# A change to a kernel

A Trainium2 kernel in raw Bass. Each change is traced through the code before it is run; then its result is given, and at the end why.

## The inputs

From the reference program:

~~~python
D_MODEL = 1024
BATCH = 1
SEQ = 256
DEPTH = 1
MEM_LEN = 256
EPS = 1e-6
M_HEADS = 4
M_DV = D_MODEL // 8
M_DQK = M_DV // 2
M_CONV = 4
M_CHUNK = 64
A_HEADS = 8
A_KV_HEADS = 2
A_DH = 64
WINDOW = 128
A_BLOCK = 128
X_HEADS = 4
X_DH = D_MODEL // X_HEADS
P_HEADS = 8
P_NKEYS = 128
P_EXPERTS = P_NKEYS * P_NKEYS
P_KEY_DIM = 128
P_TOPK = 16
P_TOKEN_BLOCK = 128
IN_SIZES = (M_HEADS * M_DQK, M_HEADS * M_DQK, M_HEADS * M_DV, M_HEADS * M_DV, M_HEADS, M_HEADS,
            A_HEADS * A_DH, A_KV_HEADS * A_DH, A_KV_HEADS * A_DH)
P_IN = sum(IN_SIZES)
MIX_WIDTH = M_HEADS * M_DV + A_HEADS * A_DH
PLE_DIM = 256
GLA_HEADS = 4
GLA_DK = D_MODEL // 8
GLA_DV = D_MODEL // 4
GLA_GATE_RANK = 16
GLA_GATE_TAU = 16.0
GLA_CHUNK = 64
MOBA_HEADS = 8
MOBA_DH = D_MODEL // 8
MOBA_BLOCK = 256
MOBA_TOPK = 3
MOBA_QCHUNK = 32
D_FF = 4 * D_MODEL
N_IN = sum(IN_SPLITS)
_drawn_inputs = setup_inputs
def setup_inputs(seed=0):
    out = dict(first_inputs(seed))
    for name, value in second_inputs(seed + 1).items():
        if name != "x":
            out[name + "_2"] = value
    return out
def setup_inputs(seed=0):
    import zlib
    import numpy as np
    out = dict(_drawn_inputs(seed))
    spreads = {}
    factors = {'g_mix': 3.775,
     'conv_b': 5.956,
     'b_igate': 200.0,
     'g_mhead': 7.543,
     'sinks': 6.415,
     'g_cross': 8.0,
     'g_mem': 8.0,
     'g_ffn': 8.0,
     'w_pq': 3.794,
     'sub_keys1': 3.843,
     'sub_keys2': 3.874,
     'expert_down': 4.24,
     'expert_up': 3.765,
     'g_final': 2.697,
     'norm_mix_2': 3.126,
     'gla_gate_b_2': 7.831,
     'gla_out_norm_2': 7.355,
     'moba_q_norm_2': 8.0,
     'moba_k_norm_2': 8.0,
     'norm_ple_2': 200.0,
     'norm_mlp_2': 8.0,
     'p_2': 6.369,
     'w_ple_gate_2': 8.0,
     'w_ple_2': 6.352}
    for name, (base, spread) in spreads.items():
        noise = np.random.default_rng([zlib.crc32(name.encode()), seed]).standard_normal(out[name].shape)
        drawn = base * np.exp(spread * noise) if base else spread * noise
        out[name] = __import__('jax').numpy.asarray(drawn.astype(out[name].dtype))
    for name, factor in factors.items():
        out[name] = (out[name] * factor).astype(out[name].dtype)
    return out
~~~

## The kernel

This version passes the check below. Parts that the changes do not touch are left out, as marked.

~~~python
from contextlib import ExitStack
import numpy as np
import concourse.bass as bass
from concourse import mybir
F32 = mybir.dt.float32
F32R = mybir.dt.float32r
I32 = mybir.dt.int32
U32 = mybir.dt.uint32
ALU = mybir.AluOpType
ACT = mybir.ActivationFunctionType
AX = mybir.AxisListType.X
EPS = 1e-6
NEG = -1e30
RING = 3
NHL = 3
NG = 8
TILES = [("akv", 1, "f"), ("qk", 1, "f"), ("aq", 1, "f"), ("mv", 1, "t"), ("mo", 1, "t"), ("wo1", 2, "t"), ("xq", 2, "f"),
# ... lines 18 to 20 left out
FIRST = {}
_n = 0
for _name, _c, _ in TILES:
    FIRST[_name] = _n
# ... lines 25 to 35 stand in the diff
NUM = {key: n for n, key in enumerate(HALVES)}
CROSS = [("q", 0), ("q", 1), ("S", 0), ("q", 2), ("S", 1), ("q", 3), ("S", 2), ("T", 0), ("S", 3), ("T", 1), ("V", 0),
         ("T", 2), ("V", 1), ("T", 3), ("V", 2), ("V", 3)]
LAST = [(0, 0, 0, 512), (0, 1, 0, 512), (1, 0, 0, 512), (1, 1, 0, 256), (1, 1, 256, 256)]
# ... lines 40 to 43 left out
    def __init__(self, sem, keys, by=1):
        dict.__init__(self)
        self.sem = sem
# ... lines 47 to 49 left out
def program(nc, A, out):
    ctx = ExitStack()
    with ctx:
        def sb(name, shape, dt=F32):
            return ctx.enter_context(nc.sbuf_tensor(name, shape, dt))
        def count(name, keys, by=1):
            return Count(ctx.enter_context(nc.semaphore(name)), keys, by)
        def landed(name):
            return (ctx.enter_context(nc.semaphore(name)), 16)
        ring = sb("ring", [128, RING, 2048])
        X = sb("X", [128, 2, 1024])
        XTT = sb("XT", [128, 2, 8, 256], F32R)
        XT = [XTT[:, z, :, :] for z in range(2)]
        HL = [[sb(f"hl{i}{z}", [128, 2048], F32R) for z in range(2)] for i in range(NHL)]
        with ExitStack() as plain:
# ... lines 65 to 70 stand in the diff
        M1 = sb("M1", [128, 256])
        DD = sb("DD", [128, 256])
        CT = sb("CT", [128, 128])
        sel = sb("sel", [4, 4, 128])
# ... lines 75 to 84 left out
        gb2 = sb("gb2", [128, 4])
        bqk = sb("bqk", [128, 2])
# ... lines 87 to 101 left out
        def pair(t):
            return t[:, :].rearrange("p (a d) -> p a d", a=2)
# ... lines 104 to 117 left out
        mem = pair(Bf[0])
# ... lines 119 to 153 left out
        gw2 = Bf[9][0:16, 1024:1536]
# ... lines 155 to 161 left out
        gv = pair(Bf[4])
        gr = pair(Bf[6])
# ... lines 164 to 169 left out
        oN = pair(Bf[7])
# ... lines 171 to 176 left out
        tmp = pair(Bf[8])
        yR = [feat(Br[j]) for j in (2, 3)]
# ... lines 179 to 187 stand in the diff
        for n in range(len(HALVES)):
            spot = {LAST_XO: "a", FIRST_PQ: "b"}.get(n, (n if n < LAST_XO else n - 2) % NHL)
# ... lines 190 to 195 stand in the diff
        for j in range(4):
            norm["bn", j] = (col(8), col(8), col(8))
# ... lines 198 to 202 left out
        xmx_, xsm = ([col(2) for _ in range(4)] for _ in range(2))
        fin = [(col(2), col(2), col(2), col(2), col(1)) for _ in range(2)]
# ... lines 205 to 214 stand in the diff
        hi = count("hi", range(len(HALVES)))
# ... lines 216 to 223 stand in the diff
        NORMS = ["x", "mem", "hm", "h1", ("h2", 0), ("h2", 1), ("final", 0), ("final", 1), ("bn", 0)]
        NORMS += [("o", j) for j in range(4)] + [("bn", j) for j in range(1, 4)] + ["x3", "x4"]
# ... lines 226 to 276 left out
        pws = count("pws", [(tb, h) for tb in range(2) for h in range(2)])
        pgs = count("pgs", LAST)
# ... lines 279 to 316 left out
        was = count("was", [(k, tb) for k in range(2) for tb in range(2)])
# ... lines 318 to 326 left out
        GROUPS = []
        def layer_groups(name, k, by):
            GROUPS.extend(((name, k, h), by(h)) for h in range(2))
# ... lines 330 to 352 left out
        layer_groups("xv", 0, lambda tb: xvs[0, tb])
# ... lines 354 to 365 left out
        layer_groups("xv", 1, lambda tb: xvs[1, tb])
# ... lines 367 to 370 left out
        GROUPS += [(("h2T", 0, 0), lo_part["h2", 0, 0]), (("xo", 0, 1), res["xo", 0, 1])]
        GROUPS += [(("h2T", 0, 1), lo_part["h2", 0, 1]), (("pq", 0, 0), qsum[0]), (("sc", 0, 0), scs[0, 0])]
        GROUPS += [(("xo", 1, 1), res["xo", 1, 1])] + [(("h2T", 1, k), lo_part["h2", 1, k]) for k in range(2)]
        GROUPS += [(("pq", 0, 1), qhs[0]), (("sc", 0, 1), scs[0, 1])]
# ... lines 375 to 380 stand in the diff
        GROUPS += [(("gv", 0, 1), gvs[0, 1]), ("lr", glrs[0]), (("gv", 1, 1), gvs[1, 1])]
        GROUPS += [(("z", hp), zs[hp]) for hp in range(2)]
        layer_groups("gq", 0, lambda h: gqs[h])
        layer_groups("gk", 0, lambda h: gks[h])
        layer_groups("gr", 0, lambda tb: grs[0, tb])
        GROUPS += [("AT", ats[0])]
        layer_groups("bq", 0, lambda tb: qns[0, tb])
        GROUPS += [(("klT", tb), klts[tb]) for tb in range(2)]
        GROUPS += [(("SA", n, hp), sas[n, hp]) for hp in range(2) for n in range(2)]
        layer_groups("gr", 1, lambda tb: grs[1, tb])
# ... lines 391 to 421 left out
        layer_groups("wo2", 1, lambda tb: res["wo2", 1, tb])
        GROUPS += [(("x3T", j), lo_part["x3", j]) for j in range(4)]
        for k in range(8):
            GROUPS += [(("up", k, h, c), usum[k, h]) for h in range(2) for c in range(2)]
# ... lines 426 to 434 stand in the diff
            FIXED.update({("h2T", tb, 0): 0, ("h2T", tb, 1): 1, ("pq", 0, tb): 2, ("sc", 0, tb): 3})
        FIXED.update({("xk", 1, 1): 5, ("hmT", 0): 5, ("hmT", 1): 2})
        for i in range(8):
            FIXED.update({("sS", i): 7 if i == 1 else i % 2, ("sT", i): 2 + i % 2, ("sV", i // 2): 4 + i // 2 % 2})
# ... lines 439 to 444 stand in the diff
        FIXED.update({("oT2", j): (2, 3, 0, 1)[j] for j in range(4)})
        for i, (name, k) in enumerate((("ga", 0), ("gb", 0), ("ga", 1), ("gb", 1), ("wa", 0), ("wa", 1))):
            FIXED.update({(name, k, tb): (2 * (i % 2) if i else 6) + tb for tb in range(2)})
        for h in range(8):
            FIXED.update({("mS", h): 4 + h % 2, ("mPT", h): 6, ("mV", h // 2): 7})
        for tb in range(2):
# ... lines 451 to 472 left out
        assert len(BANK) == len(GROUPS)
# ... lines 474 to 479 stand in the diff
        USED = {}
        def t_marks(name, k, h):
            n = NUM[name, k, h]
            MARKS.extend([(name, k, 0), (name, k, 1)] if h else [("used", n)])
# ... lines 484 to 488 left out
        USED[0] = "akv"
# ... lines 490 to 543 left out
        for h in range(8):
            for tb in range(2):
                for n in range(8):
                    i = 32 * h + 16 * tb + 2 * n
                    MARKS += [("ex", i), ("ex", i + 1)]
                    if (h, tb, n) in ASKED:
                        MARKS += [("pq", ASKED[h, tb, n])]
# ... lines 551 to 556 stand in the diff
        MARKS += [("gv", 0, 0), ("x2T", 1, 0), ("x2T", 1, 1), ("used", n), ("gv", 0, 1), "lr", ("used", n + 2), ("z", 0),
                  ("z", 1), ("gv", 1, 0), ("gv", 1, 1)]
        USED.update({n: ("used", n), n + 1: ("gv", 0, 1), n + 2: ("used", n + 2), n + 3: ("gv", 1, 1)})
        for name in ("gq", "gk"):
# ... lines 561 to 606 left out
        for k in range(8):
            for h in range(2):
                n = NUM["dn", k, h]
                if k == 7 and h:
# ... lines 611 to 618 stand in the diff
        MARKS += [("used", NUM["pg", 1, 0]), ("pg", 1, 0), ("pg", 1, 1), ("pg", 1, 2)]
        pe = count("pe", MARKS)
        def ps_of(key):
            return banks[BANK[key][0]]
        block = ctx.enter_context(nc.Block())
        @block.sync
        def _(e):
# ... lines 626 to 637 stand in the diff
                e.dma_start(out[tb * 128:tb * 128 + 128, c], SG[:, tb, c]).then_inc(outs.sem, 16)
            e.wait_ge(*outs[4])
        @block.gpsimd
        def _(e):
# ... lines 642 to 676 left out
            for i in range(256):
# ... lines 678 to 684 left out
                if i == 6:
                    e.wait_ge(*pe["pq", 0, 1])
# ... lines 687 to 696 left out
        def _(e):
            told, begun = [0], [0]
            def mark(ins, key):
                assert MARKS[told[0]] == key, (MARKS[told[0]], key)
                told[0] += 1
                return ins.then_inc(pe.sem)
            def bank(key):
                assert GROUPS[begun[0]][0] == key, (GROUPS[begun[0]][0], key)
                begun[0] += 1
                b, freed = BANK[key]
                if freed is not None:
                    e.wait_ge(*freed)
                return banks[b]
            def prod(ps, lhs, rhs, ks, start=True, stop=True, need=None):
                ks = list(ks)
                for g in range(0, len(ks), 4):
                    for a, b in TERMS:
                        for k in ks[g:g + 4]:
                            if need is not None and (a, b) == (0, 0) and (k % 2 == 0 or k == ks[0]):
                                e.wait_ge(*need[k // 2])
                            m = e.matmul(ps, lhs(a, k), rhs(b, k), start=start and (a, b, k) == (0, 0, ks[0]),
                                         stop=stop and (a, b, k) == (1, 0, ks[-1]))
                return m
            def f_half(name, k, h, src, need=None, key=None):
                n = NUM[name, k, h]
                e.wait_ge(*lo[n])
# ... lines 723 to 728 left out
            def wide_half(name, k, h, need=None):
                n = NUM[name, k, h]
                e.wait_ge(*lo[n])
# ... lines 732 to 742 left out
            def t_half(name, k, h, src, need=None):
                n = NUM[name, k, h]
                e.wait_ge(*lo[n])
                w = [p[:, :].rearrange("p (k n) -> p k n", k=4) for p in PARTS[n]]
                pss = [bank((name, k, tb)) if h == 0 else ps_of((name, k, tb)) for tb in range(2)]
                for tb in range(2):
                    m = prod(pss[tb][:, :], lambda a, k: src[a][:, k, tb * 128:tb * 128 + 128],
                             lambda b, k: w[b][:, k % 4, :], range(4 * h, 4 * h + 4), h == 0, h == 1,
                             need if tb == 0 else None)
                    if h == 1:
                        mark(m, (name, k, tb))
                if h == 0:
                    mark(m, ("used", n))
            def t_block(name, k, h, tb, src, need=None):
                n = NUM[name, k, h]
                e.wait_ge(*lo[n])
                w = [p[:, :].rearrange("p (k n) -> p k n", k=4) for p in PARTS[n]]
                ps = bank((name, k, tb)) if h == 0 else ps_of((name, k, tb))
                return prod(ps[:, :], lambda a, k: src[a][:, k, tb * 128:tb * 128 + 128],
                            lambda b, k: w[b][:, k % 4, :], range(4 * h, 4 * h + 4), h == 0, h == 1, need)
# ... lines 763 to 788 left out
            xt = [lo_part["x", j] for j in range(4)]
            e.wait_ge(*lo[0])
# ... lines 791 to 955 left out
            e.wait_ge(*lo[FIRST_PQ])
            wq = [p[:, :].rearrange("p (k n) -> p k n", k=8) for p in PARTS[FIRST_PQ]]
            ps = bank(("pq", 0, 0))
            for c in range(2):
                y = ps[:, c * 256:c * 256 + 256].rearrange("p (z t) -> p z t", z=2)
                for k in range(8):
                    if c == 0 and k % 4 == 0:
                        e.wait_ge(*lo_part["h2", 0, k // 4])
# ... lines 964 to 967 left out
            e.wait_ge(*at["sk"])
# ... lines 969 to 974 left out
            for k in range(2):
                e.wait_ge(*lo_part["h2", 1, k])
# ... lines 977 to 982 left out
            def piece(h, j):
                n, c, k0 = NUM["pq", h // 2, h % 2], j // 2, 4 * (j % 2)
                e.wait_ge(*lo[n])
# ... lines 986 to 991 left out
            def scores(h):
                ps = bank(("sc", h))
                e.wait_ge(*qhs[h])
                for tb in range(2):
                    for c in range(2):
# ... lines 997 to 1002 stand in the diff
                e.wait_ge(*dg["x2", tb])
# ... lines 1004 to 1007 left out
            for h in range(8):
                for tb in range(2):
                    for n in range(8):
# ... lines 1011 to 1019 left out
                        if (h, tb, n) in PIECES:
# ... lines 1021 to 1026 stand in the diff
            x2 = [[lo_part["x2", tb, j // 2] for j in range(4)] for tb in range(2)]
            n = NUM["gv", 0, 0]
            t_block("gv", 0, 0, 0, XT, x2[0])
            mark(t_block("gv", 0, 1, 0, XT, x2[0]), ("gv", 0, 0))
# ... lines 1031 to 1039 left out
            for hp in range(2):
                ps = bank(("z", hp))
                if hp == 0:
                    e.wait_ge(*glrs[0])
                    e.wait_ge(*at["gw2"])
# ... lines 1045 to 1202 left out
            for k in range(8):
# ... lines 1204 to 1206 left out
                for h in range(2):
# ... lines 1208 to 1211 left out
                    e.wait_ge(*lo[n])
                    w = [p[:, :].rearrange("p (k n) -> p k n", k=4) for p in PARTS[n]]
                    for tb in range(2):
# ... lines 1215 to 1217 left out
                                 r == 3 and h == 1, need)
                        if r == 3 and h == 1:
# ... lines 1220 to 1239 stand in the diff
                w = [p[:, :].rearrange("p (k n) -> p k n", k=4) for p in PARTS[n]]
                for i, (_, tb, o, c) in enumerate(LAST[2:]):
                    ps = bank(("pg", 1, i)) if h == 0 else ps_of(("pg", 1, i))
# ... lines 1243 to 1250 left out
        def _(e):
# ... lines 1252 to 1257 left out
            def split_to(n):
                while parted[0] <= min(n, len(HALVES) - 1):
                    i = parted[0]
                    parted[0] += 1
                    e.wait_ge(*ld[i])
                    if BEFORE[i] is not None:
                        e.wait_ge(*pe[USED[BEFORE[i]]])
                    if i == LAST_XO:
# ... lines 1266 to 1272 stand in the diff
                e.wait_ge(*pe[key, j])
# ... lines 1274 to 1282 left out
            def square(key, src, *waits):
                for w in waits:
                    e.wait_ge(*w)
                e.activation(junk[:, 0, :], src[:, 0, :], ACT.Square, accum_out=norm[key][0][:, 0:1]).then_inc(sqs.sem)
# ... lines 1287 to 1304 left out
            e.wait_ge(*at["gains"])
# ... lines 1306 to 1310 left out
            e.activation(avf, ps_of("akv")[:, 256:512], ACT.Copy).then_inc(akv.sem)
            split_to(3)
            e.wait_ge(*at["thin"])
            e.activation(thinr[0][:, :, :], thin[:, :, :], ACT.Copy).then_inc(thin_hi.sem)
# ... lines 1315 to 1320 left out
            e.activation(gfe, ps_of("gate")[0:8, 0:256], ACT.Copy).then_inc(gtok.sem)
            e.wait_ge(*pe["avT"])
            e.activation(avt, ps_of("avT")[:, 0:256].rearrange("p (a d) -> p a d", a=2), ACT.Copy).then_inc(avs.sem)
            for h in range(2):
                e.wait_ge(*pe["aq", 0, h])
                e.activation(aqT[:, 2 * h:2 * h + 2, :], half_ps(("aq", 0, h)), ACT.Copy).then_inc(aqs.sem)
# ... lines 1327 to 1334 left out
            for tb in range(2):
                e.wait_ge(*pe["mv", 0, tb])
                e.activation(V1[:, tb, :, 0:128], ps_of(("mv", 0, tb))[:, :].rearrange("p (h d) -> p h d", h=4),
                             ACT.Copy).then_inc(mvs.sem)
# ... lines 1339 to 1348 left out
            e.activation(ac, p4[:, :, 0, :], ACT.Copy).then_inc(acem.sem)
# ... lines 1350 to 1352 left out
            def keys(k, h):
                e.wait_ge(*pe["xk", k, h])
                e.activation(KT[:, 4 * k + 2 * h:4 * k + 2 * h + 2, :], half_ps(("xk", k, h)), ACT.Copy).then_inc(xks.sem)
            def values(k):
                for tb in range(2):
                    e.wait_ge(*pe["xv", k, tb])
                    e.activation(VX[:, tb, k * 512:k * 512 + 512], ps_of(("xv", k, tb))[:, :], ACT.Copy).then_inc(xvs.sem)
# ... lines 1360 to 1373 left out
            def part(key, dst, src, wait):
                e.wait_ge(*wait)
                e.activation(dst, src, ACT.Copy).then_inc(hi_part.sem)
# ... lines 1377 to 1384 left out
            def head_copies(j):
                if j >= 2:
                    e.wait_ge(*pe["sV", j - 2])
                for i in (2 * j, 2 * j + 1):
                    e.wait_ge(*pe["sT", i])
                    e.activation(swT[i % 4], ps_of(("sT", i))[:, 0:384], ACT.Copy).then_inc(swt.sem)
# ... lines 1391 to 1439 left out
            for p in range(4):
                k, h = p // 2, p % 2
                e.wait_ge(*pe["xq", k, h])
                e.activation(QT[:, 2 * p:2 * p + 2, :], half_ps(("xq", k, h)), ACT.Copy).then_inc(xqs.sem)
# ... lines 1444 to 1457 left out
            def square_block(tb):
                e.wait_ge(*res["xo", 1, tb])
                e.activation(XG[:, tb, :], X[:, tb, :], ACT.Square, accum_out=norm["h2", tb][0]).then_inc(sqs.sem)
            def scores_block(tb):
                e.wait_ge(*inv["h2", tb])
                e.wait_ge(*pe["sc", 0, tb])
                e.activation(sc[0][:, tb, :, :], ps_of(("sc", 0, tb))[:, 0:256].rearrange("p (c n) -> p c n", c=2),
                             ACT.Copy, scale=norm["h2", tb][0]).then_inc(scs.sem)
# ... lines 1466 to 1475 left out
            def queries(h):
                e.wait_ge(*pe[("sc", h - 1) if h > 1 else ("sc", 0, 1)])
                e.wait_ge(*pe["pq", h])
                e.activation(qhT, half_ps(("pq", h)), ACT.Copy).then_inc(qhs.sem)
# ... lines 1480 to 1506 left out
            e.wait_ge(*pe["pq", 0, 1])
            e.activation(qhT[:, :, 128:256], ps_of(("pq", 0, 1))[:, 0:256].rearrange("p (c t) -> p c t", c=2),
                         ACT.Copy).then_inc(qhs.sem)
# ... lines 1510 to 1519 left out
            def final_turned(tb, k):
                e.wait_ge(*pe["x2T", tb, k])
                ps = ps_of(("x2T", tb, k))
                for kk in range(4):
# ... lines 1524 to 1529 stand in the diff
                    final_sum(0)
# ... lines 1531 to 1537 left out
            for h in range(8):
                for tb in range(2):
                    for n in range(8):
                        i, s = 32 * h + 16 * tb + 2 * n, 16 * h + 2 * n
# ... lines 1542 to 1549 stand in the diff
                            scores(1)
                        if tb == 0 and 1 <= h < 7 and n == 0:
# ... lines 1552 to 1569 left out
            def values(k, tb):
                e.wait_ge(*pe["gv", k, tb])
                e.activation(gv[:, tb, k * 512:k * 512 + 512], ps_of(("gv", k, tb))[:, :], ACT.Copy).then_inc(gvs.sem)
# ... lines 1573 to 1576 left out
            e.activation(glr, ps_of("lr")[0:16, 0:256], ACT.Copy).then_inc(glrs.sem)
            split_to(n + 5)
            e.wait_ge(*at["gb2"])
# ... lines 1580 to 1603 left out
            for h in range(2):
                e.wait_ge(*pe["gk", 0, h])
                e.activation(kk_[:, h * 512:h * 512 + 512], ps_of(("gk", 0, h))[:, :], ACT.Copy).then_inc(gks.sem)
                split_to(n + 9 + h)
            def gate_r(k):
                for tb in range(2):
                    e.wait_ge(*pe["gr", k, tb])
                    e.activation(gr[:, tb, k * 512:k * 512 + 512], ps_of(("gr", k, tb))[:, :], ACT.Silu).then_inc(grs.sem)
# ... lines 1612 to 1616 left out
            def turned_heads(j):
                dst, k = (BQ, BK)[j // 2], j % 2
                for hp in range(2):
                    e.wait_ge(*pe["bT", j, hp])
                    e.activation(dst[:, 4 * k + 2 * hp:4 * k + 2 * hp + 2, :], half_ps(("bT", j, hp)), ACT.Copy,
                                 scale=bqk[:, j // 2:j // 2 + 1]).then_inc(bns.sem)
# ... lines 1623 to 1626 left out
            for tb in range(2):
                e.wait_ge(*pe["klT", tb])
                e.activation(klt[:, tb * 512:tb * 512 + 512], ps_of(("klT", tb))[:, :], ACT.Copy).then_inc(klts.sem)
# ... lines 1630 to 1636 left out
            e.wait_ge(*at["bqk"])
            turned_heads(0)
            split_to(n + 8)
            for j in range(4):
                tb, hp = j // 2, j % 2
                ps, ss = ps_of(("oN", tb, hp)), norm["o", j][0]
                e.wait_ge(*pe["oN", tb, hp])
# ... lines 1644 to 1658 left out
            def block_values(k):
                n = NUM["bv", k, 0]
                split_to(n + 3)
                for tb in range(2):
                    e.wait_ge(*pe["bv", k, tb])
                    e.activation(BV[:, tb, k * 512:k * 512 + 512], ps_of(("bv", k, tb))[:, :], ACT.Copy).then_inc(bvs.sem)
# ... lines 1665 to 1675 left out
                part(("oN", j), oT2[0][:, 2 * j:2 * j + 2, :], half_ps(("oT2", j)), pe["oT2", j])
# ... lines 1677 to 1685 left out
            for h in range(11):
# ... lines 1687 to 1694 left out
                if 2 <= h < 10:
# ... lines 1696 to 1699 left out
                    e.activation(moT[p % 2], ps_of(("mPT", p))[:, 0:384], ACT.Copy).then_inc(mot.sem)
# ... lines 1701 to 1712 left out
            for j in range(2):
                gained("x3", j, "x3T", XT[0], 5)
            for j in range(2, 4):
                gained("x3", j, "x3T", XT[0], 5)
# ... lines 1717 to 1724 stand in the diff
                    e.wait_ge(*pe["up", k, h])
                    if k:
                        e.wait_ge(*usq[k - 1, h])
                    for i in range(2):
                        m = e.activation(rel[h][:, i, :], ps_of(("up", k, h, i))[:, 256:512], ACT.Copy)
                    m.then_inc(rlu.sem)
# ... lines 1731 to 1751 stand in the diff
            e.wait_ge(*inv["x4"])
            for k, tb, o, n in LAST:
                e.wait_ge(*pe["pg", k, tb + o // 256])
                e.activation(SG[:, tb, k * 512 + o:k * 512 + o + n], ps_of(("pg", k, tb + o // 256))[:, 0:n], ACT.Sigmoid,
                             scale=norm["x4"][0][:, tb:tb + 1]).then_inc(pgs.sem)
            assert parted[0] == len(HALVES)
        @block.vector
        def _(e):
# ... lines 1760 to 1767 left out
            def split_to(n):
                while parted[0] <= min(n, len(HALVES) - 1):
                    i = parted[0]
# ... lines 1771 to 1777 stand in the diff
                ps = ps_of((key, j))
# ... lines 1779 to 1782 left out
                m.then_inc(lo_part.sem)
            def part(key, dst, c, src):
                e.wait_ge(*hi_part[key])
                e.tensor_tensor(dst[1][:, c, :], src, dst[0][:, c, :].bitcast(F32), ALU.subtract).then_inc(lo_part.sem)
# ... lines 1787 to 1815 left out
            e.wait_ge(*at["x1"])
# ... lines 1817 to 1827 left out
            e.wait_ge(*at["convw"])
            e.wait_ge(*at["convb"])
# ... lines 1830 to 1845 left out
            e.wait_ge(*at["bif"])
# ... lines 1847 to 1859 left out
            e.wait_ge(*at["mem"])
            token_norm("mem", mem)
            for tb in range(2):
                diagonal(2 + tb, norm["mem"][0][:, tb:tb + 1]).then_inc(dg.sem)
            split_to(10)
            e.wait_ge(*at["gmh"])
# ... lines 1866 to 1871 left out
            e.wait_ge(*at["sinks"])
# ... lines 1873 to 1982 left out
                e.tensor_copy(xPT[p % 2], ps_of(("XT", p))[:, :]).then_inc(xpt.sem)
# ... lines 1984 to 2002 left out
            def turned(tb, k):
                e.wait_ge(*hi_part["h2", tb, k])
# ... lines 2005 to 2009 left out
                m.then_inc(lo_part.sem)
# ... lines 2011 to 2014 left out
            e.wait_ge(*sqs["h2", 0])
            inverse_root(("h2", 0), 1024)
            residual("xo", 0, 1)
            e.wait_ge(*pe["pq", 0, 0])
# ... lines 2019 to 2123 left out
                e.scalar_tensor_tensor(XG[:, tb, :], X[:, tb, :], norm["h2", tb][0], GB[:, :], ALU.mult,
                                       ALU.mult).then_inc(xgs.sem)
# ... lines 2126 to 2131 left out
            e.wait_ge(*at["gffn"])
            scaled(0)
            e.wait_ge(*sqs["h2", 1])
# ... lines 2135 to 2147 left out
            def gain_sum(tb):
                e.wait_ge(*at["gfin"])
# ... lines 2150 to 2171 left out
            def final_turned(tb, k):
                e.wait_ge(*hi_part["x2", tb, k])
# ... lines 2174 to 2178 left out
                m.then_inc(lo_part.sem)
# ... lines 2180 to 2193 left out
            for h in range(8):
                for tb in range(2):
                    if h + tb > 0:
                        e.wait_ge(*ready[h, tb])
                    for n in range(8):
# ... lines 2199 to 2212 left out
                        if i == 0:
                            split_to(FIRST_PQ + 1)
# ... lines 2215 to 2222 stand in the diff
            split_to(n)
            residual_sum(1)
# ... lines 2225 to 2237 left out
            for h in range(2):
# ... lines 2239 to 2241 left out
                e.wait_ge(*pe["gq", 0, h])
                e.scalar_tensor_tensor(qd[:, c], ps_of(("gq", 0, h))[:, :], 128.0 ** -0.5, et[:, c], ALU.mult,
                                       ALU.mult).then_inc(gqs.sem)
# ... lines 2245 to 2247 left out
            e.wait_ge(*ets["k"])
            e.wait_ge(*gks[1])
# ... lines 2250 to 2256 stand in the diff
                    e.wait_ge(*grs[k, tb])
                    e.tensor_tensor(y, y, GB[:, k * 512:k * 512 + 512], ALU.mult).then_inc(grg.sem)
# ... lines 2259 to 2272 left out
                                    ss[:, 4 * tb:4 * tb + 4].unsqueeze(2).to_broadcast([128, 4, 128]),
                                    ALU.mult).then_inc(qns.sem)
# ... lines 2275 to 2286 stand in the diff
                    e.wait_ge(*pe["SA", n, hp])
                    if n == 0:
                        e.tensor_copy(SA[0][:, hp * 512:hp * 512 + 512], ps[:, :]).then_inc(sas.sem)
                    else:
# ... lines 2291 to 2297 left out
                                                       ALU.mult, ALU.add)
# ... lines 2299 to 2307 stand in the diff
                ps = ps_of(("oN", tb, hp))
                e.wait_ge(*sqs["o", j])
                inverse_root(("o", j), 256)
                for c in range(2):
                    h = 2 * hp + c
                    m = e.scalar_tensor_tensor(oN[:, tb, h * 256:h * 256 + 256], ps[:, c * 256:c * 256 + 256],
# ... lines 2314 to 2326 stand in the diff
                name, k, h = GATED[i]
                if name == "wa" and h:
                    c = slice(k * 512, k * 512 + 512)
                    for tb in range(2):
                        e.wait_ge(*pe[name, k, tb])
                        e.wait_ge(*gas[k, tb])
                        e.tensor_tensor(yg[:, tb, c], ps_of((name, k, tb))[:, :], SGA[:, tb, c], ALU.mult).then_inc(was.sem)
# ... lines 2334 to 2389 left out
            settle(e.tensor_tensor(rsq, norm["x3"][0], norm["x3"][0], ALU.mult))
            for k in range(8):
                for h in range(2):
# ... lines 2393 to 2399 left out
                    e.scalar_tensor_tensor(sqr[h], rel[h], 0.0, rel[h], ALU.max, ALU.mult).then_inc(usq.sem)
# ... lines 2401 to 2408 stand in the diff
                e.scalar_tensor_tensor(x, ps_of(("dn", k, tb))[:, :], rsq[:, tb:tb + 1], x, ALU.mult,
                                       ALU.add).then_inc(res.sem)
            n = NUM["dn", 0, 0]
# ... lines 2412 to 2416 left out
            for j in range(2):
# ... lines 2418 to 2429 stand in the diff
                y = SG[:, tb, c]
                e.wait_ge(*pgs[k, tb, o, n])
                settle(e.tensor_tensor(y, y, PW[:, tb, c], ALU.mult))
                e.tensor_tensor(y, y, X[:, tb, c], ALU.add).then_inc(pgo.sem)
            assert parted[0] == len(HALVES)
def layout(inp):
# ... lines 2436 to 2456 left out
    src = {"qk": w[:, 0:512], "aq": aq, "mv": w[:, 512:1024], "mo": w[:, 1024:1536], "wo1": wo,
           "xq": g["w_xq"][0], "xk": g["w_xk"][0], "xv": g["w_xv"][0], "xo": g["w_xo"][0], "pq": g["w_pq"][0]}
    v = g["w_in_2"][0]
    at = 0
    for name, n in (("gq", 512), ("gk", 512), ("gv", 1024), ("lr", 16), ("gr", 1024), ("bq", 1024), ("bk", 1024),
                    ("bv", 1024), ("ga", 1024), ("gb", 1024)):
        src[name] = v[:, at:at + n]
# ... lines 2464 to 2467 left out
    wt = np.stack([t for name, _, kind in TILES for t in halves(src[name], kind)])
    thin = np.concatenate([w[:, 1536:1544], src["lr"]], axis=1)
    return {
# ... lines 2471 to 2484 left out
        "wple": np.ascontiguousarray(g["w_ple_2"][0].reshape(2, 128, 1024).transpose(1, 0, 2)).reshape(128, 2048),
    }
def kernel(**inputs):
# ... lines 2488 to 2494 stand in the diff
    r = _run(nc, [{f"in_{n}": a for n, a in arrays.items()}], core_ids=[0])
    return r.results[0]["out_0"].reshape(1, 256, 1024)
~~~

## The check

Each version is built for the chip and then run in the instruction-level simulator with its race detector on. The run must end, and the outputs must be finite and agree with the reference within bounds. A version can fail by a data race, a semaphore race, a deadlock, NaN or inf, wrong values, a read of memory that it has not written, or a refusal by the build. The simulator fills memory that was never written with NaN and refuses most reads of bytes that still belong to an earlier tile.

## Change 1, to the kernel above

~~~diff
--- before.py
+++ after.py
@@ -25,11 +25,11 @@
     _n += 1 if _name == "akv" else 2 * _c
 LAYERS = [("akv", 0), ("qk", 0), ("aq", 0), ("mv", 0), ("mo", 0), ("xk", 0), ("xk", 1), ("xv", 0), ("wo1", 0),
           ("wo1", 1), ("xv", 1), ("xq", 0), ("xq", 1), ("xo", 0), ("xo", 1), ("pq", 0), ("pq", 1), ("pq", 2),
-          ("pq", 3), ("gv", 0), ("gv", 1), ("gq", 0), ("gk", 0), ("gr", 0), ("bq", 0), ("gr", 1), ("bq", 1),
+          ("pq", 3), ("ple", 0), ("gv", 0), ("gv", 1), ("gq", 0), ("gk", 0), ("gr", 0), ("bq", 0), ("gr", 1), ("bq", 1),
           ("bk", 0), ("bv", 0), ("bk", 1), ("bv", 1), ("ga", 0), ("gb", 0), ("ga", 1), ("gb", 1), ("wa", 0),
           ("wa", 1), ("wb", 0), ("wb", 1), ("wo2", 0), ("wo2", 1), ("up", 0), ("up", 1), ("up", 2), ("up", 3),
           ("up", 4), ("up", 5), ("up", 6), ("up", 7), ("dn", 0), ("dn", 1), ("dn", 2), ("dn", 3), ("dn", 4),
-          ("dn", 5), ("dn", 6), ("dn", 7), ("ple", 0), ("pg", 0), ("pg", 1)]
+          ("dn", 5), ("dn", 6), ("dn", 7), ("pg", 0), ("pg", 1)]
 HALVES = [(name, k, h) for name, k in LAYERS for h in range(1 if name in ("akv", "ple") else 2)]
 _n = HALVES.index(("wo1", 0, 1))
 HALVES[_n:_n + 2] = [("wo1", 1, 0), ("wo1", 0, 1)]
@@ -65,6 +65,9 @@
             Bf = [plain.enter_context(nc.sbuf_tensor(f"B{i}", [128, 2048], F32)) for i in range(11)]
         Br = [sb(f"R{i}", [128, 2048], F32R) for i in range(11)]
         GB = sb("GB", [128, 1024])
+        PWB = sb("PW", [128, 2048])
+        pT = sb("pT", [128, 2, 256])
+        pR = [sb(f"pR{z}", [128, 2, 256], F32R) for z in range(2)]
         banks = [ctx.enter_context(nc.psum_tensor(f"ps{i}", [128, 512], F32)) for i in range(8)]
         ident = sb("ident", [128, 128])
         ones = sb("ones", [128, 128])
@@ -179,9 +182,7 @@
         U = [[feat(Br[j + 4 * z]) for z in range(2)] for j in range(4)]
         rel = [Bf[8][:, 1024 * j:1024 * j + 512].rearrange("p (a b) -> p a b", a=2) for j in range(2)]
         sqr = [Bf[8][:, 1024 * j + 512:1024 * j + 1024].rearrange("p (a b) -> p a b", a=2) for j in range(2)]
-        pT = Bf[10][:, 1024:1536].rearrange("p (k t) -> p k t", k=2)
-        pR = [Br[10][:, 512 * z:512 * z + 512].rearrange("p (k t) -> p k t", k=2) for z in range(2)]
-        PW = pair(Bf[5])
+        PW = pair(PWB)
         SG = pair(Bf[6])
         LAST_XO, FIRST_PQ = NUM["xo", 1, 1], NUM["pq", 0, 0]
         PARTS, BEFORE, held_by = [], [], {}
@@ -190,6 +191,8 @@
             PARTS.append({"a": [Br[4], Br[5]], "b": [Br[8], Br[9]]}[spot] if spot in ("a", "b") else HL[spot])
             BEFORE.append(held_by.get(spot))
             held_by[spot] = n
+        def loaded(n):
+            return PWB[:, :] if HALVES[n][0] == "ple" else ring[:, n % RING, :]
         norm = {key: (col(2), col(2), col(2)) for key in ("x", "mem", "h1", "x3", "x4")}
         norm.update({("h2", tb): (col(1), col(1), col(1)) for tb in range(2)})
         norm["hm"] = (col(8), col(8), col(8))
@@ -205,10 +208,11 @@
         mom, mos = ([col(2) for _ in range(8)] for _ in range(2))
         rsq = col(2)
         at = {n: landed(f"c_{n}") for n in ("x0", "x1", "gains", "convw", "convb", "bif", "sinks", "gmh", "sk", "thin",
-                                            "mem", "gb2", "bqk", "gffn", "gfin", "ggn", "gw2", "pT")}
+                                            "mem", "gb2", "bqk", "gffn", "gfin", "ggn", "gw2", "pT", "wple")}
         ld = {}
         for i in range(RING):
             ld.update(count(f"ring{i}", [n for n in range(len(HALVES)) if n % RING == i], 16))
+        ld[NUM["ple", 0, 0]] = at["wple"]
         gath = {}
         for i in range(NG):
             gath.update(count(f"rows{i}", [n for n in range(256) if n % NG == i], 16))
@@ -216,8 +220,9 @@
         lo = count("lo", range(len(HALVES)))
         SETS = [(s, j) for s in ("x", "mem") for j in range(4)] + [("hm", 0), ("hm", 1)]
         SETS += [(s, j) for s in ("att", "h1", "o") for j in range(4)]
-        SETS += [(s, tb, k) for s in ("h2", "x2") for tb in range(2) for k in range(2)]
-        SETS += [(s, j) for s in ("oN", "m", "y", "x3") for j in range(4)] + [("p", 0)]
+        SETS += [("h2", tb, k) for tb in range(2) for k in range(2)] + [("p", 0)]
+        SETS += [("x2", tb, k) for tb in range(2) for k in range(2)]
+        SETS += [(s, j) for s in ("oN", "m", "y", "x3") for j in range(4)]
         SETS += [("x4", j) for j in range(4)]
         hi_part = count("hi_part", SETS)
         lo_part = count("lo_part", SETS)
@@ -375,6 +380,7 @@
         GROUPS += [(("acc", tb, h), h3[tb, h]) for tb in range(2) for h in range(2)]
         for h in range(1, 8):
             GROUPS += [(("pq", h), qhs[h]), (("sc", h), scs[h])]
+        GROUPS += [(("ple", tb, h), pws[tb, h]) for tb in range(2) for h in range(2)]
         GROUPS += [(("x2T", 0, k), lo_part["x2", 0, k]) for k in range(2)]
         GROUPS += [(("gv", 0, 0), gvs[0, 0])] + [(("x2T", 1, k), lo_part["x2", 1, k]) for k in range(2)]
         GROUPS += [(("gv", 1, 0), gvs[1, 0])]
@@ -426,9 +432,8 @@
         for k in range(2):
             layer_groups("dn", k, lambda tb, k=k: res["dn", k, tb])
         GROUPS += [(("x4T", j), lo_part["x4", j]) for j in range(2)]
-        GROUPS += [(("ple", tb, h), pws[tb, h]) for tb in range(2) for h in range(2)]
-        GROUPS += [(("x4T", j), lo_part["x4", j]) for j in range(2, 4)]
-        layer_groups("pg", 0, lambda tb: pgs[0, tb, 0, 512])
+        GROUPS += [(("pg", 0, 0), pgs[0, 0, 0, 512])] + [(("x4T", j), lo_part["x4", j]) for j in range(2, 4)]
+        GROUPS += [(("pg", 0, 1), pgs[0, 1, 0, 512])]
         GROUPS += [(("pg", 1, i), pgs[LAST[2 + i]]) for i in range(3)]
         FIXED = {("xo", 0, 0): 4, ("xo", 1, 0): 5, ("xo", 0, 1): 6, ("xo", 1, 1): 7}
         for tb in range(2):
@@ -439,6 +444,7 @@
         for tb in range(2):
             FIXED.update({("xv", 0, tb): 6 + tb, ("wo1", 0, tb): 6 + tb, ("wo1", 1, tb): tb, ("xv", 1, tb): 4 + tb,
                           ("h1T", tb): 2 + tb, ("h1T", 2 + tb): 6 + tb})
+        FIXED.update({("ple", tb, h): 2 * tb + h for tb in range(2) for h in range(2)})
         for k in range(2):
             FIXED.update({("x2T", 0, k): k, ("gv", k, 0): 2 + k, ("x2T", 1, k): 4 + k, ("gv", k, 1): 6 + k})
         FIXED.update({"lr": 0, ("z", 0): 1, ("z", 1): 4})
@@ -474,6 +480,7 @@
         PIECES = {(0, 0, j): (1, j) for j in range(4)}
         PIECES.update({(h - 2, 1, 2 * j + 1): (h, j) for h in range(2, 8) for j in range(4)})
         ASKED = {at_: h for at_, (h, j) in PIECES.items() if j == 3}
+        FEATURES = {(7, 0, 6): (0, 0), (7, 0, 7): (0, 1), (7, 1, 0): (1, 0), (7, 1, 1): (1, 1)}
         SCORED = {(0, 0, 5): 1}
         SCORED.update({(h - 1, 0, 1): h for h in range(2, 8)})
         MARKS = []
@@ -551,6 +558,9 @@
                         USED[NUM["pq", ASKED[h, tb, n] // 2, ASKED[h, tb, n] % 2]] = ("pq", ASKED[h, tb, n])
                     if (h, tb, n) in SCORED:
                         MARKS += [("sc", SCORED[h, tb, n])]
+                    if (h, tb, n) in FEATURES:
+                        MARKS += [("ple", *FEATURES[h, tb, n])]
+                        USED[NUM["ple", 0, 0]] = MARKS[-1]
                     if (h, tb, n) == (7, 1, 4):
                         MARKS += [("x2T", 0, 0), ("x2T", 0, 1)]
         n = NUM["gv", 0, 0]
@@ -611,8 +621,6 @@
                     MARKS += [("x4T", 0), ("x4T", 1)]
                 MARKS += [("dn", k // 4, 0), ("dn", k // 4, 1)] if k % 4 == 3 and h else [("used", n)]
                 USED[n] = MARKS[-1]
-        MARKS += [("ple", tb, h) for tb in range(2) for h in range(2)]
-        USED[NUM["ple", 0, 0]] = MARKS[-1]
         MARKS += [("x4T", 2), ("x4T", 3)]
         for h in range(2):
             t_marks("pg", 0, h)
@@ -626,12 +634,16 @@
             for tb in range(2):
                 e.dma_start(X[:, tb, :], A["x"][tb * 128:tb * 128 + 128, :]).then_inc(at[f"x{tb}"][0], 16)
             for n, (name, k, h) in enumerate(HALVES):
+                if (name, k, h) == ("xv", 0, 0):
+                    e.dma_start(PWB[:, :], A["wple"]).then_inc(at["wple"][0], 16)
+                    e.dma_start(pT[:, :, :], A["pT"]).then_inc(at["pT"][0], 16)
+                if name == "ple":
+                    continue
                 if n >= RING:
                     e.wait_ge(*lo[n - RING])
                 if n in (NUM["gv", 0, 0], NUM["gv", 0, 1]):
                     e.wait_ge(*gath[254 + n - NUM["gv", 0, 0]])
-                src = A["wple"] if name == "ple" else A["wt"][FIRST[name] + 2 * k + h]
-                e.dma_start(ring[:, n % RING, :], src).then_inc(ld[n][0], 16)
+                e.dma_start(ring[:, n % RING, :], A["wt"][FIRST[name] + 2 * k + h]).then_inc(ld[n][0], 16)
             for k, tb, o, n in LAST:
                 c = slice(k * 512 + o, k * 512 + o + n)
                 e.wait_ge(*pgo[k, tb, o, n])
@@ -997,6 +1009,15 @@
                         m = e.matmul(ps[:, (2 * tb + c) * 128:(2 * tb + c) * 128 + 128],
                                      qhT[:, c, tb * 128:tb * 128 + 128], skT[:, c, :], start=True, stop=True)
                 mark(m, ("sc", h))
+            def features(tb, h):
+                n = NUM["ple", 0, 0]
+                w = [p[:, :].rearrange("p (k n) -> p k n", k=2) for p in PARTS[n]]
+                ps = bank(("ple", tb, h))
+                e.wait_ge(*lo[n])
+                e.wait_ge(*lo_part["p", 0])
+                m = prod(ps[:, :], lambda a, k: pR[a][:, k, tb * 128:tb * 128 + 128],
+                         lambda b, k: w[b][:, k, h * 512:h * 512 + 512], range(2))
+                mark(m, ("ple", tb, h))
             def turn_block(tb, k):
                 ps = bank(("x2T", tb, k))
                 e.wait_ge(*hgs[tb])
@@ -1021,6 +1042,8 @@
                             piece(*PIECES[h, tb, n])
                         if (h, tb, n) in SCORED:
                             scores(SCORED[h, tb, n])
+                        if (h, tb, n) in FEATURES:
+                            features(*FEATURES[h, tb, n])
                         if (h, tb, n) == (7, 1, 4):
                             for k in range(2):
                                 turn_block(0, k)
@@ -1220,20 +1243,12 @@
                             mark(m, ("dn", hf, tb))
                     if not (r == 3 and h == 1):
                         mark(m, ("used", n))
-            n = NUM["ple", 0, 0]
-            e.wait_ge(*lo[n])
-            e.wait_ge(*lo_part["p", 0])
-            w = [p[:, :].rearrange("p (k n) -> p k n", k=2) for p in PARTS[n]]
-            for tb in range(2):
-                for h in range(2):
-                    ps = bank(("ple", tb, h))
-                    m = prod(ps[:, :], lambda a, k: pR[a][:, k, tb * 128:tb * 128 + 128],
-                             lambda b, k: w[b][:, k, h * 512:h * 512 + 512], range(2))
-                    mark(m, ("ple", tb, h))
+            xt = [lo_part["x4", j] for j in range(4)]
+            t_block("pg", 0, 0, 0, XT, xt)
             for j in range(2, 4):
                 flip("x4T", j, "dn")
-            for h in range(2):
-                t_half("pg", 0, h, XT, [lo_part["x4", j] for j in range(4)])
+            mark(t_block("pg", 0, 0, 1, XT), ("used", NUM["pg", 0, 0]))
+            t_half("pg", 0, 1, XT, xt)
             for h in range(2):
                 n = NUM["pg", 1, h]
                 e.wait_ge(*lo[n])
@@ -1266,7 +1281,7 @@
                         e.wait_ge(*pe["wo1", 1, 1])
                     if i == FIRST_PQ:
                         e.wait_ge(*pe["XT", 3])
-                    e.activation(PARTS[i][0][:, :], ring[:, i % RING, :], ACT.Copy).then_inc(hi.sem)
+                    e.activation(PARTS[i][0][:, :], loaded(i), ACT.Copy).then_inc(hi.sem)
             def fetch(name, dst, src):
                 e.dma_start(dst, src).then_inc(at[name][0], 16)
             def gained(s, j, key, dst, g):
@@ -1524,6 +1539,9 @@
                     m = e.activation(XT[0][:, 4 * k + kk, tb * 128:tb * 128 + 128], ps[:, kk * 128:kk * 128 + 128],
                                      ACT.Copy, scale=gains[:, 4, 4 * k + kk:4 * k + kk + 1])
                 m.then_inc(hi_part.sem)
+            def features(tb, h):
+                e.wait_ge(*pe["ple", tb, h])
+                e.activation(PW[:, tb, h * 512:h * 512 + 512], ps_of(("ple", tb, h))[:, :], ACT.Copy).then_inc(pws.sem)
             def first_block(n):
                 if n == 0:
                     e.wait_ge(*idx[7, 1])
@@ -1542,8 +1560,13 @@
                         if i > 0:
                             row_gelu(i, tb, s)
                             row_diagonals(i, tb, s)
-                        if tb == 0 and h < 7 and n == 2:
-                            split_to(min(FIRST_PQ + 2 + h, NUM["gv", 0, 0] - 1))
+                        if tb == 0 and h < 6 and n == 2:
+                            split_to(FIRST_PQ + 2 + h)
+                        if (h, tb, n) == (7, 0, 3):
+                            split_to(NUM["ple", 0, 0])
+                            part(("p", 0), pR[0][:, :, :], pT[:, :, :], at["pT"])
+                        if (h, tb, n - 1) in FEATURES or (h, tb, n) == (7, 1, 0):
+                            features(*FEATURES[(h, tb, n - 1) if n else (7, 0, 7)])
                         if (h, tb, n) == (0, 0, 4):
                             queries(1)
                         if (h, tb, n) == (0, 0, 6):
@@ -1717,8 +1740,6 @@
             split_to(n + 6)
             square("x3", X, res["wo2", 1, 0])
             sqrt("x3")
-            e.wait_ge(*was[1, 1])
-            fetch("pT", pT, A["pT"])
             for k in range(8):
                 for h in range(2):
                     c = slice(4 * (k % 2) + 2 * h, 4 * (k % 2) + 2 * h + 2)
@@ -1731,21 +1752,15 @@
                     split_to(NUM["up", k, h] + 3)
                     e.wait_ge(*usq[k, h])
                     e.activation(U[k // 2][0][:, c, :], sqr[h], ACT.Copy).then_inc(uhi.sem)
-                if k == 6:
-                    part(("p", 0), pR[0], pT, at["pT"])
             n = NUM["dn", 0, 0]
             for i in range(15):
                 split_to(n + i + 3)
             for j in range(2):
                 gained("x4", j, "x4T", XT[0], 6)
             split_to(n + 18)
-            for tb in range(2):
-                for h in range(2):
-                    e.wait_ge(*pe["ple", tb, h])
-                    e.activation(PW[:, tb, h * 512:h * 512 + 512], ps_of(("ple", tb, h))[:, :], ACT.Copy).then_inc(pws.sem)
-            split_to(n + 19)
             for j in range(2, 4):
                 gained("x4", j, "x4T", XT[0], 6)
+            split_to(n + 19)
             square("x4", X, res["dn", 1, 0])
             sqrt("x4")
             split_to(n + 20)
@@ -1771,7 +1786,7 @@
                     parted[0] += 1
                     e.wait_ge(*hi[i])
                     w = PARTS[i]
-                    e.tensor_tensor(w[1][:, :], ring[:, i % RING, :], w[0][:, :].bitcast(F32),
+                    e.tensor_tensor(w[1][:, :], loaded(i), w[0][:, :].bitcast(F32),
                                     ALU.subtract).then_inc(lo.sem)
             def gained(s, j, key, dst, g):
                 e.wait_ge(*hi_part[s, j])
@@ -2215,8 +2230,11 @@
                         ops = ((7, 7, 6, 6, 2, 0, 0, 4), (6, 6, 6, 4, 2, 4, 4, 4), (4, 4, 3, 3, 2, 4, 4, 4))[min(2 * h + tb, 2)][n]
                         for _ in range(ops):
                             next(ahead, None)
-                        if tb == 0 and h < 7 and n == 3:
-                            split_to(min(FIRST_PQ + 2 + h, NUM["gv", 0, 0] - 1))
+                        if tb == 0 and h < 6 and n == 3:
+                            split_to(FIRST_PQ + 2 + h)
+                        if (h, tb, n) == (7, 0, 4):
+                            split_to(NUM["ple", 0, 0])
+                            part(("p", 0), pR, slice(0, 2), pT[:, :, :])
                         if (h, tb) == (7, 1):
                             first_block(n)
             n = NUM["gv", 0, 0]
@@ -2250,7 +2268,7 @@
             e.tensor_tensor(kd, kk_, et, ALU.mult).then_inc(kds.sem)
             e.wait_ge(*ets["l"])
             e.tensor_tensor(klT, kk_, zb, ALU.mult).then_inc(kds.sem)
-            split_to(48)
+            split_to(49)
             def gate_r(k):
                 for tb in range(2):
                     y = gr[:, tb, k * 512:k * 512 + 512]
@@ -2275,12 +2293,12 @@
             e.wait_ge(*at["ggn"])
             gate_r(0)
             settle(e.memset(AT, 0.0))
-            split_to(49)
+            split_to(50)
             e.wait_ge(*pe["AT"])
             e.copy_predicated(AT.rearrange("p (a b) -> p a b", b=64),
                               cmask[:, :].bitcast(I32).unsqueeze(1).to_broadcast([128, 8, 64]),
                               ps_of("AT")[:, :].rearrange("p (a b) -> p a b", b=64)).then_inc(ats.sem)
-            split_to(50)
+            split_to(51)
             for n in range(3):
                 for hp in range(2):
                     ps = ps_of(("SA", n, hp))
@@ -2299,9 +2317,9 @@
                         m.then_inc(sas.sem)
                 if n == 1:
                     head_norm(0)
-                    split_to(51)
+                    split_to(52)
             gate_r(1)
-            split_to(53)
+            split_to(54)
             e.wait_ge(*grg[1, 1])
             for j in range(4):
                 tb, hp = j // 2, j % 2
@@ -2314,13 +2332,13 @@
                                                norm["o", j][0][:, c:c + 1], gr[:, tb, h * 256:h * 256 + 256], ALU.mult,
                                                ALU.mult)
                 m.then_inc(ons.sem)
-            split_to(55)
+            split_to(56)
             head_norm(1)
-            split_to(57)
+            split_to(58)
             head_norm(2)
-            split_to(61)
+            split_to(62)
             head_norm(3)
-            split_to(63)
+            split_to(64)
             for j in range(4):
                 part(("oN", j), oT2, slice(2 * j, 2 * j + 2), half_ps(("oT2", j)))
             def gated(i):
@@ -2401,8 +2419,6 @@
                     split_to(NUM["up", k, h] + 3)
                     e.wait_ge(*uhi[k, h])
                     e.tensor_tensor(u[1][:, c, :], sqr[h], u[0][:, c, :].bitcast(F32), ALU.subtract).then_inc(ulo.sem)
-                if k == 6:
-                    part(("p", 0), pR, slice(0, 2), pT)
             def down(k, tb):
                 e.wait_ge(*pe["dn", k, tb])
                 x = X[:, tb, k * 512:k * 512 + 512]
@@ -2418,12 +2434,12 @@
                 gained("x4", j, "x4T", XT, 6)
             for tb in range(2):
                 down(1, tb)
-            split_to(n + 19)
+            split_to(n + 18)
             for j in range(2, 4):
                 gained("x4", j, "x4T", XT, 6)
+            split_to(n + 19)
             e.wait_ge(*res["dn", 1, 1])
             token_norm("x4", X)
-            split_to(n + 20)
             e.wait_ge(*pws[1, 1])
             for k, tb, o, n in LAST:
                 c = slice(k * 512 + o, k * 512 + o + n)
@@ -2488,7 +2504,7 @@
     import concourse.bacc as _bacc
     from concourse.bass_utils import run_bass_kernel_spmd as _run
     arrays = layout(inputs)
-    nc = _bacc.Bacc("TRN2", target_bir_lowering=False, num_devices=1)
+    nc = _bacc.Bacc("TRN2", target_bir_lowering=False, num_devices=1, dynamic_dma_scratch_size=4096)
     A = {n: nc.dram_tensor(f"in_{n}", a.shape, F32, kind="ExternalInput").ap() for n, a in arrays.items()}
     out = nc.dram_tensor("out_0", (256, 1024), F32, kind="ExternalOutput").ap()
     program(nc, A, out)
~~~

### Trace

1. The hunks, in the diff's order:
 - `LAYERS`: "ple" moves from behind "dn" to behind `("pq", 3)`.
 - New SBUF: `PWB` 8192 bytes per partition, `pT` 2048, `pR` two of 2048. The old `pT`, `pR`, `PW` views of `Bf[10]`, `Br[10]`, `Bf[5]` go.
 - `loaded(n)`: `PWB` for ple, otherwise `ring[:, n % RING, :]`.
 - `at` gains "wple", and `ld[NUM["ple", 0, 0]]` is replaced by it.
 - `SETS`: `("p", 0)` now lies between "h2" and "x2".
 - `GROUPS`, `FIXED`, `FEATURES`, `MARKS`, `USED`: ple in banks 0 to 3 during expert head 7; the tail order of "pg" and "x4T" changes.
 - sync: loads `PWB` and `pT` at `("xv", 0, 0)`, and skips ple in the ring.
 - TensorE: `features`, and a split first half of "pg".
 - ScalarE and VectorE: `loaded(i)`, moved splits of ple and p, feature copies, constants raised by one.
 - `kernel`: `dynamic_dma_scratch_size=4096`.

2. The index of ple. "akv" gives one half. The layers from "qk" to `("pq", 3)` are 18 and give 36 more, so these halves are 0 to 36 and ple is n = 37. The "wo1" slice exchanges two entries for two and keeps the length. Then "gv" is 38 to 41, "gq" 42 and 43, "gk" 44 and 45, "gr" 0 46 and 47. The constants 48 to 49, 49 to 50 and so on move by the one index that ple now takes, which agrees.

3. Does the ring's reuse order survive the skipped index? Load n waits `e.wait_ge(*lo[n - RING])`. Load 40 shares slot 1 with load 34, because 37 is not loaded there, and waits `lo[37]`. `lo` is counted in index order by one engine's splits, so `lo[37]` follows `lo[34]`. Slot 1 is free by then: no overwrite.

4. Do the ring semaphores still count right? The keys come from an unaltered line: `ld.update(count(f"ring{i}", [n for n in range(len(HALVES)) if n % RING == i], 16))`. For i = 1 the keys are 1, 4, 7, ..., 34, 37, 40, 43, and so on. Key 37 is in that list, since 37 % 3 = 1. The body of `Count` is partly left out; its use with `by=16` and as `ld[n]` passed to `wait_ge` has the j-th key wait for 16·j. Thus 1 waits 16, 34 (12th) waits 192, 37 (13th) 208, 40 (14th) 224, 43 (15th) 240.
 `ld[NUM["ple", 0, 0]] = at["wple"]` alters only entry 37. Entry 40 stays (ring1, 224).

5. Who increments ring1? Only the loop's `e.dma_start(ring[:, n % RING, :], ...).then_inc(ld[n][0], 16)`. For ple the loop does `if name == "ple": continue`, and its data arrives through `at["wple"]`. By hand: loads 1 to 34 bring ring1 to 12·16 = 192. Index 37 adds nothing. Load 40 brings it to 208. The next on ring1 is load 43, to 224.

6. What waits on ring1 ≥ 224? ScalarE's `split_to` does `e.wait_ge(*ld[i])` with i = 40 before the copy that increments `hi`. VectorE's split of 40 does `e.wait_ge(*hi[i])` and then increments `lo`. So `lo[40]` needs ring1 at 224.
 Can load 43 supply it? Its issue follows `e.wait_ge(*lo[n - RING])`, which is `lo[40]`. Load 43 needs `lo[40]`, `lo[40]` needs `hi[40]`, `hi[40]` needs 224, and 224 needs load 43. The cycle is closed. No other increment exists: the sync loop is the sole issuer onto `ld[n][0]`, and the fetches elsewhere use `at`.

7. Do the halves before it run? ScalarE: for h < 6, `split_to(FIRST_PQ + 2 + h)` with `FIRST_PQ` = 29 reaches 36 at h = 5. At (7,0,3) `split_to(37)` waits `at["wple"]` at 16, met by the early `PWB` load. Then come 38 (ring2) and 39 (ring0), whose counts have no gap. The value for 40 is the first wrong one, and ScalarE and the sync queue both stop there. TensorE then stops too. It is not a wait that other data meets too early: the count falls short.

8. Might the build refuse first? SBUF growth is 8192 + 2048 + 4096 = 14336 bytes per partition. The Trainium skill's SBUF page gives a 16 KiB descriptor scratch, so the new argument presumably returns 12288, leaving a net 2048. The full total cannot be formed, as many allocations are left out.
 The program's own asserts: in head 7 the order is `MARKS` "ex" pair, "pq", "sc", "ple", then "x2T" at (7,1,4). TensorE calls piece, scores, features, turn_block in that order, and `GROUPS` puts "ple" behind the last "sc" and ahead of "x2T". In the tail, `t_block` takes pg tb 0, two flips take x4T 2 and 3, `t_block` takes pg tb 1, and marks run x4T 2, x4T 3, `("used", ...)`. These orders agree.

9. The remaining places. `("p", 0)` in `SETS`: ScalarE's part runs at (7,0,3), behind "h2" and ahead of "x2" in row (7,1); VectorE's runs at (7,0,4), with `first_block` only from (7,1). Order kept.
 `PWB` is overwritten by the feature copies after `pe["ple", tb, h]`, whose matmul followed `e.wait_ge(*lo[n])`; VectorE's split read `PWB` before that `lo`. No conflict.
 ScalarE's feature picks: n = 7 takes (7,0,6); (7,1,0) takes (7,0,7); then n = 1 and n = 2 take (7,1,0) and (7,1,1). All four occur, in order.
 Whether banks 0 to 3 collide with "acc" or the diagonals in head 7 rests on lines left out.
 In the tail, `t_block("pg", 0, 0, 0, XT, xt)` waits x4 parts 0 and 1; `t_half` h = 1 waits parts 2 and 3 at k = 4 and 6. That closes.

10. Weighing. The ring1 count is short by 16 on every schedule from index 40 on, and its supplier sits behind the waiter. Nothing printed fails ahead of it; the space total is the open point. The forecast is a hang at the split of half 40, with the load of half 43 waiting on it.

Verdict before the run: it deadlocks (chance of passing: 3 in 100).

### Result

The version deadlocked.

~~~text
DeadlockException: Deadlock detected!
simulate(): machine quiescent with 33 timeline(s) still parked — deadlock:
  core 0 I-11362: parked on SemWait { wait: SyncWait { sync_type: semaphore, id: 136, ant_name: Some("root"), wait_mode: sem_ge_imm, wait_value: Some(8), wait_reg: None }, receive_overhead_ns: 7 }
  core 0 I-12110: parked on SemWait { wait: SyncWait { sync_type: semaphore, id: 96, ant_name: Some("barrier_Pool_Activation_PE_DVE_SP_gather"), wait_mode: sem_ge_imm, wait_value: Some(4), wait_reg: None }, receive_overhead_ns: 8 }
  core 0 I-140: parked on SemWait { wait: SyncWait { sync_type: semaphore, id: 131, ant_name: Some("lo"), wait_mode: sem_ge_imm, wait_value: Some(41), wait_reg: None }, receive_overhead_ns: 0 }
[cut]
~~~

## Trying a fix

Step 6 found it: "lo" at 41 is `lo[40]`, the wait before load 43. The "root" line (8) and barrier line (4) are likely followers; the message is cut. `ld.update(...)` must omit ple, which the `continue` skips; other keys already match their loads.

~~~diff
--- before.py
+++ after.py
@@ -212,5 +212,5 @@
         ld = {}
         for i in range(RING):
-            ld.update(count(f"ring{i}", [n for n in range(len(HALVES)) if n % RING == i], 16))
+            ld.update(count(f"ring{i}", [n for n in range(len(HALVES)) if n % RING == i and HALVES[n][0] != "ple"], 16))
         ld[NUM["ple", 0, 0]] = at["wple"]
         gath = {}
~~~

Without key 37, `ld[40]` asks ring1 for 208, which load 40 itself brings, and load 43 brings 224; every later key drops by 16 likewise. `ld[37]` still comes from `at["wple"]`. Semaphores and space are unchanged. The remaining risk is a second fault behind half 40: the raised split constants, the reordered "pg" and "x4T" tail, or banks chosen in left-out lines. The printed orders agree, so a pass is likely. Chance of passing: 83 in 100.

The patched version passed the check.

The run confirms the cure. The printed part of the message shows the wait for `lo[40]` but not the one on ring1, so it is this pass that ties the hang to ring1's count. With key 37 gone, ring1's thresholds match its loads again; the patched version was not run on a chip. The patch adds no wait and gives up no part of the change. The pass also answers the doubt about a second fault behind half 40, as far as this check sees. The raised split constants and the reordered tail passed together, not each alone. No printed place needs the same mend.

## Why change 1 failed

The rule, from the code: each key that `count` gives a place in a semaphore's order needs its increment whenever a later key is waited for, because every later key's threshold includes it. Before the change, the sync loop loaded ple through the ring like any other half, so its key was paid.

A chip would hang too (not run); the Trainium skill's page on hangs lists unsatisfiable semaphore waits as a usual cause.

The trace in hindsight. The forecast was right, with the right cause; steps 4 to 6 decided it and hold. Step 4 rested on the partly left-out body of `Count`; the results bear its reading out. The space doubt in step 8 is settled, since the build produced a program that ran; that does not confirm the presumed 12288 bytes returned. As to the doubt in step 9 about banks 0 to 3, the patched version has the same lines there and the check found no conflict.

To carry over. When one item is taken out of a counted stream of operations, check that the list that assigns the semaphore values drops it too, or that something else still makes its increment; replacing only its own entry leaves every later threshold on that semaphore one increment too high.
